# A change to a kernel

A Trainium2 kernel in Tile for eight cores. Each change is traced through the code before it is run; then its result is given, and at the end why.

## The inputs

From the reference program:

~~~python
D_MODEL = 1024
BATCH = 1
SEQ = 512
DEPTH = 2
N_MEM = 256
EPS = 1e-6
MOBA_HEADS = 8
MOBA_HEAD_DIM = 64
MOBA_BLOCK = 256
MOBA_TOPK = 3
MOBA_Q_CHUNK = 64
A_WIDTH = MOBA_HEADS * MOBA_HEAD_DIM
POOL_WINDOWS = (2, 4, 8, 16)
POOL_GROUP = 128
POOL_WIDTH = POOL_GROUP * len(POOL_WINDOWS)
EV_IN = 3 * A_WIDTH + POOL_WIDTH
EV_MIX = A_WIDTH + POOL_WIDTH
SGU_GROUPS = 4
SGU_GROUP = 128
SGU_CHUNK = 128
SGU_WIDTH = SGU_GROUPS * SGU_GROUP
DN_HEADS = 4
DN_HEAD_DIM = 128
DN_WIDTH = DN_HEADS * DN_HEAD_DIM
DN_CONV = 4
DN_CHUNK = 64
OD_SPLITS = [2 * SGU_WIDTH, 2 * SGU_WIDTH + 3 * DN_WIDTH,
             2 * SGU_WIDTH + 4 * DN_WIDTH, 2 * SGU_WIDTH + 4 * DN_WIDTH + DN_HEADS]
OD_IN = 2 * SGU_WIDTH + 4 * DN_WIDTH + 2 * DN_HEADS
OD_MIX = SGU_WIDTH + DN_WIDTH
XATTN_HEADS = 4
XATTN_HEAD_DIM = D_MODEL // XATTN_HEADS
D_FF = 256 * ((8 * D_MODEL // 3 + 255) // 256)
FFN_CONV = 3
N_EVEN = (DEPTH + 1) // 2
N_ODD = DEPTH // 2
~~~

The reference program's inputs, by name, type and shape, before any split over the cores:

~~~text
x: bfloat16 [1, 512, 1024]
mem: bfloat16 [1, 256, 1024]
mem_norm: bfloat16 [1024]
norm_mix: bfloat16 [2, 1024]
norm_xattn: bfloat16 [2, 1024]
norm_ffn: bfloat16 [2, 1024]
ev_w_in: bfloat16 [1, 1024, 2048]
pool_w: bfloat16 [1, 4, 128, 128]
pool_scale: bfloat16 [1, 512]
ev_w_out: bfloat16 [1, 1024, 1024]
od_w_in: bfloat16 [1, 1024, 3080]
sgu_ln_g: bfloat16 [1, 512]
sgu_ln_b: bfloat16 [1, 512]
sgu_w: bfloat16 [1, 4, 128, 128]
sgu_b: bfloat16 [1, 4, 128]
dn_conv: bfloat16 [1, 4, 1536]
dn_a_log: bfloat16 [1, 4]
dn_dt_bias: bfloat16 [1, 4]
dn_norm_g: bfloat16 [1, 128]
od_w_out: bfloat16 [1, 1024, 1024]
xattn_wq: bfloat16 [2, 1024, 1024]
xattn_wkv: bfloat16 [2, 1024, 2048]
xattn_wo: bfloat16 [2, 1024, 1024]
ffn_w_up: bfloat16 [2, 1024, 5632]
ffn_conv: bfloat16 [2, 3, 5632]
ffn_w_down: bfloat16 [2, 2816, 1024]
final_norm: bfloat16 [1024]
~~~

## The kernel

This version passes the check below. Parts that the changes do not touch are left out, as marked.

~~~python
import numpy as np
import ml_dtypes
from concourse import mybir
import concourse.bass as bass
BF = mybir.dt.bfloat16
F32 = mybir.dt.float32
F16 = mybir.dt.float16
AF = mybir.ActivationFunctionType
ALU = mybir.AluOpType
AX = mybir.AxisListType
EPS = 1e-6
ALL8 = ("core_a", "core_b", "hbm")
G8 = [list(range(8))]
DBG = None
def input_shard_spec():
    return {"ffn_w_down": (None, ALL8, None)}
def _consts():
    i = np.arange(128)
    ident = np.eye(128)
    ones = np.ones((128, 128))
    bias = np.where(i[None, :] <= i[:, None], 0.0, -1e30)
    sl = (i[:, None] > i[None, :]) * 1.0
    su = (i[:, None] < i[None, :]) * 1.0
    ui = (i[:, None] <= i[None, :]) * 1.0
# ... lines 25 to 36 left out
def kernel(tc, ins, outs):
# ... lines 38 to 43 left out
    V, S, P, T = nc.vector, nc.scalar, nc.gpsimd, nc.tensor
    with tc.sbuf_pool(name="cst", bufs=1) as cp, tc.sbuf_pool(name="wk", bufs=1) as wp, \
# ... lines 46 to 58 left out
        NS = mybir.DependencyInfo(mybir.DependencyClass.NoSync, mybir.DependencyReason.DATA)
        SY = mybir.DependencyInfo(mybir.DependencyClass.Sync, mybir.DependencyReason.DATA)
        LNEXP, SILU, GELU = "natural_log_exp_and_others", "silu_and_others", "gelu_apprx_tanh_and_others"
        def after(a, b, kind=NS):
            tc.add_manual_dep(a.ins, b.ins.name, kind, reason="order")
        def preload(name, prev=None):
            p = S.preload_act_table_set(name)
            if prev is not None:
                after(p, prev)
            return p
        wz = cp.tile([128, 512], BF, name="wz")
        V.memset(wz[:], 0.0)
        pwarm = pp.tile([128, 512], F32, name="pwarm", tag="warm", bufs=1)
        def warm(n):
            for _ in range(n):
                T.matmul(pwarm[:], lhsT=wz[:, 0:128], rhs=wz[:], start=True, stop=True)
        def psf(name):
            return pp.tile([128, 512], F32, name=name, tag="ps", bufs=7)
        def psb(name):
            return pp.tile([128, 1024], BF, name=name, tag="ps", bufs=7)
        def psh(name):
            return pp.tile([128, 1024], F16, name=name, tag="ps", bufs=7)
# ... lines 81 to 83 left out
        gall = cp.tile([16, 128], BF, name="gall")
        cb = cp.tile([128, 3, 128], BF, name="cb")
        sl_(out=cb[:], in_=cb_d[:].rearrange("p (a n) -> p a n", a=3))
        sl_(out=gall[:, :], in_=ins["norm_mix"][:, :].rearrange("l (k f) -> (l k) f", f=128))
        identb, onesb, mbias = [cb[:, k, :] for k in range(3)]
        xnat = [wp.tile([128, 2, 1024], BF, name=f"xnat{t}", tag=f"pay{t}", bufs=1) for t in range(2)]
# ... lines 90 to 93 left out
        wa = ep.tile([128, 8, 128], BF, name="wa")
        wb = ep.tile([128, 8, 128], BF, name="wb")
# ... lines 96 to 100 left out
        cf = cp.tile([128, 2, 128], F32, name="cf")
        ld(out=cf[:], in_=cf_d[:].rearrange("p (a n) -> p a n", a=2))
        uif, idf = cf[:, 0, :], cf[:, 1, :]
        memn = ep.tile([128, 2, 1024], BF, name="memn")
        ld(out=memn[:], in_=ins["mem"][0].rearrange("(t p) n -> p t n", p=128))
        NG = 74
        galb = cp.tile([NG, 128], BF, name="galb")
        gl(out=galb[0:8, :], in_=ins["mem_norm"][:].rearrange("(k f) -> k f", f=128))
        gl(out=galb[73:74, :], in_=ins["pool_scale"][:, bass.ds(gp_hd * 128, 128)])
        pw = ep.tile([64, 128], BF, name="pw")
        pwf = ins["pool_w"][0].rearrange("g c d -> (g c) d")
        gl(out=pw[:], in_=pwf[bass.ds(g64, 64), :])
        band = cp.tile([128, 3, 128], F16, name="band")
# ... lines 114 to 125 left out
        def load_wkv(l):
            w = ep.tile([128, 8, 256], BF, name=f"wkv{l}")
            src = ins["xattn_wkv"][l].rearrange("(k p) n -> p k n", p=128)
            ld(out=w[:, :, 0:128], in_=src[:, :, bass.ds(pid * 128, 128)])
            ld(out=w[:, :, 128:256], in_=src[:, :, bass.ds(pid * 128 + 1024, 128)])
            wkv.append(w)
        load_wkv(0)
        evo = wp.tile([128, 2, 1024], BF, name="evo", tag="ag0", bufs=1)
        evo_p, wo_a = evo[:, 0, :], evo[0:64, 1, :]
        ld(out=evo_p, in_=ins["ev_w_out"][0][bass.ds(hd * 128 + 512, 128), :])
        wo_m0 = cp.tile([128, 1024], F16, name="wo_m0")
        ld(out=wo_a, in_=ins["ev_w_out"][0][bass.ds(c64, 64), :])
        chh = cp.tile([128, 4, 128], F16, name="chh")
        ld(out=chh[:], in_=ch_d[:].rearrange("p (a n) -> p a n", a=4))
        ident, ones, nsl, ui = [chh[:, k, :] for k in range(4)]
        xown = wp.tile([64, 1024], BF, name="xown", tag="act", bufs=1)
# ... lines 142 to 144 left out
        def load_xattn(l):
            wq[l] = cp.tile([128, 8, 1024], BF, name=f"wq{l}", tag="wq", bufs=1)
            wox[l] = cp.tile([128, 8, 1024], BF, name=f"wox{l}", tag="wox", bufs=1)
            r = []
            for k in range(0, 8, 2):
                r.append(ld(out=wq[l][:, k:k + 2, :], in_=ins["xattn_wq"][l].rearrange("(k p) n -> p k n", p=128)[:, k:k + 2, :]))
            for k in range(0, 8, 2):
                r.append(ld(out=wox[l][:, k:k + 2, :], in_=ins["xattn_wo"][l].rearrange("(k p) n -> p k n", p=128)[:, k:k + 2, :]))
            return r
        wup, wdn = [None, None], [None, None]
        def load_ffn(l):
            wup[l] = cp.tile([128, 8, 2, 352], BF, name=f"wup{l}", tag="wup", bufs=1)
            wdn[l] = cp.tile([128, 3, 1024], BF, name=f"wdn{l}", tag="wdn", bufs=1)
            src = ins["ffn_w_up"][l].rearrange("(k p) n -> p k n", p=128)
            r = []
            for q in range(2):
                r.append(ld(out=wup[l][:, :, q, :], in_=src[:, :, bass.ds(pid * 352 + 2816 * q, 352)]))
            r.append(ld(out=wdn[l][:, 0:2, :], in_=ins["ffn_w_down"][l][0:256, :].rearrange("(k p) n -> p k n", p=128)))
            r.append(ld(out=wdn[l][0:96, 2, :], in_=ins["ffn_w_down"][l][256:352, :]))
            return r
        fcr = cp.tile([12, 352], BF, name="fcr")
        ld(out=fcr[:], in_=ins["ffn_conv"][:, :, :].rearrange("l j (q n) -> (l j q) n", q=2)[:, bass.ds(pid * 352, 352)])
        load_xattn(0)
        epst = cp.tile([128, 3], F32, name="epst")
        V.memset(epst[:, 0:1], EPS)
        V.memset(epst[:, 1:2], 4 * EPS)
        V.memset(epst[:, 2:3], -float(np.log(16.0)))
        gcol = cp.tile([128, 16 + NG], F32, name="gcol")
        warm(8)
        pg = psb("pg")
        T.transpose(pg[:, 0:16], gall[:, :], identb[0:16, 0:16])
        V.tensor_copy(gcol[:, 0:16], pg[:, 0:16])
        G_MIX = 0
        G_MEM, G_XA, G_FF, G_FIN, G_DNC, G_DNP, G_DNG, G_PS = [16 + z for z in (0, 8, 24, 40, 48, 60, 72, 73)]
        def rsqrt_act(out, in_, scale):
            S.activation(out, in_, AF.Ln, scale=scale, bias=epst[0:out.shape[0], 0:1])
            return S.activation(out, out, AF.Exp, scale=-0.5)
        ssx = ep.tile([128, 4], F32, name="ssx")
        def sqx(t):
            junk = wp.tile([128, 1024], BF, name="junkx", tag="y", bufs=4)
            return S.activation(junk[:], xnat[t // 2][:, t % 2, :], AF.Square, accum_out=ssx[:, t:t + 1])
# ... lines 186 to 192 left out
        xT = [wp.tile([128, 4, 512], BF, name=f"xT{a}", tag=f"rc{a}", bufs=1) for a in range(2)]
        for b in range(4):
            (S.copy if b == 2 else V.tensor_copy)(xT[b // 2][:, 2 * (b % 2):2 * (b % 2) + 2, :].rearrange("p a n -> p (a n)"), psx[b][:])
        wah, wal, wbh, wbl = [ep.tile([128, 8, 128], F16, name=n) for n in ("wah", "wal", "wbh", "wbl")]
# ... lines 197 to 205 left out
        rsb = wp.tile([128, 4, 128], F32, name="rsb", tag="y", bufs=4)
        V.tensor_copy(rsb[:], ssx[:].unsqueeze(2).to_broadcast([128, 4, 128]))
        qs8 = cp.tile([128, 1], F32, name="qs8")
        V.memset(qs8[0:64, :], 0.125)
        V.memset(qs8[64:128, :], 1.0)
        ssm = ep.tile([128, 2], F32, name="ssm")
        RB = wp.tile([128, 512], F32, name="RB", tag="y", bufs=4)
        pwT = ep.tile([128, 64], F16, name="pwT")
        P.tensor_copy(wo_m0[0:64, :], wo_a)
        memT = ep.tile([128, 8, 256], F16, name="memT")
        memL = ep.tile([128, 8, 256], F16, name="memL")
        qv = ep.tile([128, 512], F32, name="qv")
        kp = ep.tile([128, 512], F32, name="kp")
        pqv, pkp = psf("pqv"), psf("pkp")
        WS = (((wah, wal), pqv), ((wbh, wbl), pkp))
        def main_mm(k, ws, ps):
            for j in range(2):
                T.matmul(ps[:], lhsT=ws[j][:, k, :], rhs=xT[k // 4][:, k % 4, :], start=(k + j == 0), stop=(k + j == 8))
# ... lines 224 to 247 left out
        st = ep.tile([128, 4, 4], F32, name="st")
# ... lines 249 to 260 left out
        vp = ep.tile([128, 4, 2, 64], F16, name="vp")
        vpl = ep.tile([128, 4, 2, 64], F16, name="vpl")
        fl = lambda a: a.rearrange("p a b c -> p (a b c)")
        pes = []
        for z, (i, n, pS) in enumerate(pSs):
            V.reduce_max(st[:, i, 1:2], pS[:, 0:n], axis=AX.X, negate=True)
            pe = ep.tile([128, 512], F16, name="pe", bufs=4)
# ... lines 268 to 276 left out
        def mem_k(l, part):
            if part == 0:
                kvs[l] = psf("pk")
            pk = kvs[l]
            for k in range(8):
                T.matmul(pk[:, 0:256], lhsT=wkv[l][:, k, 0:128], rhs=(memT, memL)[part][:, k, :], start=(k + part == 0), stop=(k == 7 and part == 1 - l))
        def mem_v(l):
            pk, pv_ = kvs[l], psf("pv_")
            if l == 0:
                rsm = wp.tile([128, 2, 128], F32, name="rsm", tag="rsm", bufs=1)
# ... lines 287 to 293 left out
            KT = F32 if l == 0 else F16
            ks = ep.tile([128, 256], KT, name=f"ks{l}")
            vs_ = ep.tile([128, 256], F16, name=f"vs_{l}")
# ... lines 297 to 300 left out
        def mem_send(l):
            KT, ks, vs_ = kvs[l]
            kt = cp.tile([128, 8, 256], KT, name=f"kt{l}")
            vt = cp.tile([128, 8, 256], F16, name=f"vt{l}")
            with tc.collective(replica_groups=G8, shared_outs=[kt[:], vt[:]], sems=2, stream="kv") as cc:
                i1 = cc.remote_dma_broadcast_einops(kt[:], ks[:], remote_sem=cc.sems[0], repeat="R p f -> S p R f")
                i2 = cc.remote_dma_broadcast_einops(vt[:], vs_[:], remote_sem=cc.sems[1], repeat="R p f -> S p R f")
                cc.wait_inc(cc.sems[0], i1, acquire=[kt[:]])
                cc.wait_inc(cc.sems[1], i2, acquire=[vt[:]])
            kv.append((kt, vt))
        RBm = ep.tile([128, 256], F32, name="RBm")
        mix = ep.tile([128, 512], F16, name="mix")
        pmix = psf("pmix")
        pTss = []
        def att_T(z):
            (i, n, pS), pe = pSs[z], pes[z]
            pT = psh("pT")
            for j in range(i + 1):
                T.transpose(pT[:, 128 * j:128 * j + 128], pe[:, 128 * j:128 * j + 128], ident)
            pTs = ep.tile([128, 512], F16, name="pTs", bufs=2)
            V.tensor_copy(pTs[:, 0:n], pT[:, 0:n])
            pTss.append(pTs)
        def att_O(z):
            i, n, pS = pSs[z]
            for j in range(i + 1):
                for y, vv in enumerate((vp, vpl)):
                    T.matmul(pmix[0:64, 128 * i:128 * i + 128], lhsT=vv[:, j, 0, :], rhs=pTss[z][:, 128 * j:128 * j + 128], start=(j + y == 0), stop=(j == i and y == 1))
# ... lines 328 to 356 left out
        for t in range(2):
            junk = wp.tile([128, 1024], BF, name="junkm", tag="y", bufs=4)
            S.activation(junk[:], memn[:, t, :], AF.Square, accum_out=ssm[:, t:t + 1])
        rsqrt_act(ssm[:], ssm[:], 1.0 / 1024)
        h = wp.tile([128, 512], F32, name="h_in", tag="h", bufs=3)
        S.copy(h[:], px[:, 0:512])
        def lastpool():
            return next(i for i in reversed(nc.cur_bb.bb.instructions) if i.engine == mybir.EngineType.Pool)
        cnt = [0]
        lastev = [None]
        def evac(out, in_):
            cnt[0] += 1
            lastev[0] = S.copy(out, in_) if cnt[0] % 2 else V.tensor_copy(out, in_)
        def H(hf):
            return slice(256 * hf, 256 * hf + 256)
        def proj_exchange(parts, nm, pre=None):
            pay = [wp.tile([128, 8, 256], F16, name=f"pay{a}" + nm, tag=f"pay{a}", bufs=1) for a in range(2)]
            rc = [wp.tile([128, 8, 256], F16, name=f"rc{a}" + nm, tag=f"rc{a}", bufs=1) for a in range(2)]
# ... lines 375 to 390 left out
        def gather(srcs, nm, dt=F16, extra=None):
            ev = [wp.tile([128, 8, 256], dt, name=f"ag{a}" + nm, tag=f"ag{a}", bufs=1) for a in range(2)]
            if extra is not None:
                srcs, ev = srcs + [extra[0]], ev + [extra[1]]
            n = len(ev)
            with tc.collective(replica_groups=G8, shared_outs=[e[:] for e in ev], sems=n) as cc:
                inc = [cc.remote_dma_broadcast_einops(ev[a][:], srcs[a], remote_sem=cc.sems[a], repeat="R p f -> S p R f") for a in range(n)]
                for a in range(n):
                    cc.wait_inc(cc.sems[a], inc[a], acquire=[ev[a][:]])
            return ev
        def r3(ap):
            return ap.rearrange("p (k t) -> p k t", t=64)
        def bc(col, hf):
            return gcol[:, col + 4 * hf:col + 4 * hf + 4].unsqueeze(2).to_broadcast([128, 4, 64])
        def b4t(ap):
            return ap.unsqueeze(1).to_broadcast([128, 4, 64])
        last = [None]
        def add_partials(rc, hprev, nm):
            pss = []
            for a in range(2):
                ps = psf("psum" + nm)
                T.matmul(ps[:, 0:256], lhsT=idf, rhs=hprev[:, H(a)], start=True, stop=False)
                pss.append(ps)
            for a in range(2):
                for r in range(8):
                    T.matmul(pss[a][:, 0:256], lhsT=ident, rhs=rc[a][:, r, :], start=False, stop=(r == 7))
            return [ps[:, 0:256] for ps in pss]
        def save(hs, nm, prev):
            h = wp.tile([128, 512], F32, name="h" + nm, tag="h", bufs=3)
            for a in range(2):
                after(V.tensor_copy(h[:, H(a)], hs[a]), prev)
            if DBG: DBG({"m0": "h_mix0"}.get(nm, "h_" + nm), h[:])
            return h
        def squares(hs, nm):
            sq = [wp.tile([128, 256], BF, name=f"sq{a}" + nm, tag=f"sq{a}", bufs=2) for a in range(2)]
            for a in range(2):
                S.activation(sq[a][:], hs[a], AF.Square)
            return sq
        def stats(sq, nm, bias=None):
            pm = psf("pm" + nm)
            for k in range(8):
                T.matmul(pm[:, 0:64], lhsT=onesb, rhs=sq[k // 4][:, 64 * (k % 4):64 * (k % 4) + 64], start=(k == 0), stop=(k == 7))
            rs = wp.tile([128, 64], F32, name="rs" + nm, tag="rs", bufs=2)
            S.activation(rs[:], pm[:, 0:64], AF.Ln, scale=1.0 / 1024, bias=epst[:, 0:1])
            last[0] = S.activation(rs[:], rs[:], AF.Exp, scale=-0.5, bias=0.0 if bias is None else bias)
            return rs
        lastq = [None]
        def xattn(l, hs, hnm):
            nm = f"x{l}"
            xh = wp.tile([128, 512], F16, name="xh" + nm, tag="xh", bufs=1)
            sq = squares(hs, nm)
            if l == 0:
                xgf = wp.tile([128, 512], F32, name="xgf" + nm, tag="xgn", bufs=2)
                xl = wp.tile([128, 512], F16, name="xl" + nm, tag="xl", bufs=1)
# ... lines 445 to 456 left out
            qT = wp.tile([128, 512], F32 if l == 0 else F16, name="qT" + nm, tag="qT", bufs=1)
            pscs = [psf("psc0"), psf("psc1")]
            def qmm(a):
                for ft in range(4):
                    for k in range(8):
                        for j, xx in enumerate(xin):
                            T.matmul(pqs[a][:, 64 * ft:64 * ft + 64], lhsT=wq[l][:, k, 128 * (4 * a + ft):128 * (4 * a + ft) + 128], rhs=xx[:, 64 * k:64 * k + 64], start=(k + j == 0), stop=(k == 7 and j == len(xin) - 1))
            sx = wp.tile([128, 8], F32, name="sx" + nm, tag="sx", bufs=2)
            pe = wp.tile([128, 512], F16, name="pex" + nm, tag="pex", bufs=2)
            def smm(a):
                V.tensor_tensor(r3(qT[:, H(a)]), r3(pqs[a][:, 0:256]), b4t(rs[:]), op=ALU.mult)
                for b in range(2):
                    o = pscs[a][64 * b:64 * b + 64, 0:256]
                    for j in range(2):
                        f = 2 * (2 * a + b) + j
                        T.matmul(o, lhsT=qT[:, 64 * f:64 * f + 64], rhs=kt[:, f, :], start=(j == 0), stop=(j == 1))
                V.reduce_max(sx[:, 2 + a:3 + a], pscs[a][:, 0:256], axis=AX.X, negate=True)
                lastq[0] = S.activation(pe[:, H(a)], pscs[a][:, 0:256], AF.Exp, bias=sx[:, 2 + a:3 + a], accum_out=sx[:, 4 + a:5 + a])
                V.reciprocal(sx[:, 6 + a:7 + a], sx[:, 4 + a:5 + a])
                V.tensor_scalar(pe[:, H(a)], pe[:, H(a)], sx[:, 6 + a:7 + a], None, op0=ALU.mult)
            pTs = [wp.tile([128, 256], F16, name=f"pTs{a}" + nm, tag=f"pTsx{a}", bufs=1) for a in range(2)]
            oT = wp.tile([128, 512], F16, name="oT" + nm, tag="oT", bufs=2)
            def tmm(a):
                pT = psh("pTx")
                for m in range(2):
                    T.transpose(pT[:, 128 * m:128 * m + 128], pe[:, 256 * a + 128 * m:256 * a + 128 * m + 128], ident)
                V.tensor_copy(pTs[a][:], pT[:, 0:256])
            def vmm(a):
                po = psf("pox")
                for fl_ in range(4):
                    b, f = fl_ // 2, 4 * a + fl_
                    for m in range(2):
                        T.matmul(po[:, 64 * fl_:64 * fl_ + 64], lhsT=vt[:, f, 128 * m:128 * m + 128], rhs=pTs[a][:, 128 * m + 64 * b:128 * m + 64 * b + 64], start=(m == 0), stop=(m == 1))
                S.copy(oT[:, H(a)], po[:, 0:256])
# ... lines 491 to 508 left out
        def norm_T(hs, gofs, nm, hnm=None, final=False):
            sq = squares(hs, nm)
            xg = wp.tile([128, 512], F32, name="xgn" + nm, tag="xgn", bufs=2)
# ... lines 512 to 515 left out
            xn = wp.tile([128, 512], F16, name="xn" + nm, tag="xn", bufs=2)
# ... lines 517 to 523 left out
            for a in range(2):
                xn = wp.tile([128, 256], F16, name=f"xn{a}" + nm, tag=f"xnh{a}", bufs=1)
# ... lines 526 to 538 left out
        fcol = cp.tile([128, 3, 12], F32, name="fcol")
        TW = (128, 128, 96)
# ... lines 541 to 546 left out
        def lm(**kw):
            m2loads.append(ld(**kw))
        odw = ins["od_w_in"][0].rearrange("(k p) n -> p k n", p=128)
        wqkv = cp.tile([128, 8, 384], BF, name="wqkv")
        wgu = cp.tile([128, 8, 128], BF, name="wgu")
        wvs = cp.tile([128, 8, 64], BF, name="wvs")
        wba = cp.tile([128, 8, 8], BF, name="wba")
        oneh = cp.tile([128, 4], F32, name="oneh")
        oneh_d = nc.inline_tensor(np.eye(4, dtype=np.float32), name="oneh")
        wo_m1 = cp.tile([128, 1024], BF, name="wo_m1")
        sguw = cp.tile([128, 128], BF, name="sguw")
        sgub = cp.tile([1, 128], BF, name="sgub")
        lng = cp.tile([128, 2, 64], BF, name="lng")
        dsc = cp.tile([128, 2, 4], BF, name="dsc")
# ... lines 561 to 578 left out
        def ag_rhs(ev, k):
            return ev[k // 4][:, :, 64 * (k % 4):64 * (k % 4) + 64]
        def p8(ap):
            return ap.rearrange("p (r t) -> p r t", r=8)
        def ffn(l, ev, nm):
            act = wp.tile([128, 3, 512], F16, name="act" + nm, tag="act", bufs=1)
            ys = {}
            def up(i, q, pu, ks):
                m = TW[i]
                for k in ks:
                    mm = T.matmul(p8(pu[0:m, :]), lhsT=wup[l][:, k, q, 128 * i:128 * i + m], rhs=ag_rhs(ev, k), start=(k == 0), stop=(k == 7))
                return mm
            def conv(i, q, pu):
                m = TW[i]
                y = wp.tile([128, 512], F32, name="y" + nm, tag="y", bufs=4)
                y2 = wp.tile([128, 512], F16, name="y2" + nm, tag="y2", bufs=4)
                c = lambda j: fcol[0:m, i, l * 6 + j * 2 + q:l * 6 + j * 2 + q + 1]
                P.memset(y[0:m, 0:2], 0.0)
                S.activation(y[0:m, 2:512], pu[0:m, 0:510], AF.Copy, scale=c(0))
                V.scalar_tensor_tensor(y[0:m, 1:512], pu[0:m, 0:511], c(1), y[0:m, 1:512], op0=ALU.mult, op1=ALU.add)
                V.scalar_tensor_tensor(y2[0:m, :], pu[0:m, :], c(2), y[0:m, :], op0=ALU.mult, op1=ALU.add)
                ys[(i, q)] = y2
            def glu(i):
                m = TW[i]
                sg = wp.tile([128, 512], F16, name="sg" + nm, tag="sg", bufs=2)
                ls = S.activation(sg[0:m, :], ys[(i, 0)][0:m, :], AF.Silu)
                V.tensor_tensor(act[0:m, i, :], sg[0:m, :], ys[(i, 1)][0:m, :], op=ALU.mult)
                return ls
# ... lines 607 to 648 left out
        dp = dpc.__enter__()
        xn, h = norm_T(hs, G_MIX + 8, "m1", "f0")
        sb = dp.tile([128, 7, 4], F32, name="sb")
        bb, xa, t1, t2, xm, al, dt_ = [sb[:, k, :] for k in range(7)]
        bg = dp.tile([128, 8], F32, name="bg")
        ebg = dp.tile([128, 8, 8], F32, name="ebg")
# ... lines 655 to 664 left out
        S.activation(t1, t1, AF.Exp, scale=-1.0)
        e0 = S.activation(t2, t2, AF.Ln, bias=1.0)
        plG = preload(GELU, e0)
        V.tensor_scalar(xm, xa, 0.0, None, op0=ALU.max)
        V.tensor_scalar(t1, t1, 1.0, None, op0=ALU.add)
        V.reciprocal(bg[:, 0:4], t1)
        V.tensor_tensor(xm, xm, t2, op=ALU.add)
# ... lines 672 to 674 left out
        dg = dp.tile([128, 3, 4, 128], F16, name="dg")
# ... lines 676 to 679 left out
        raw = dp.tile([128, 3, 515], F16, name="raw")
        P.memset(raw[:, :, 0:3], 0.0)
        lnq = dp.tile([128, 2], F32, name="lnq")
        V.memset(lnq[:, 0:1], -0.5 * float(np.log(128.0)))
        V.memset(lnq[:, 1:2], 0.0)
        qkvT = dp.tile([128, 3, 512], F16, name="qkvT")
        pjs, sqk = {}, {}
        def proj(q, ks=range(8)):
            if 0 in ks:
                pjs[q] = psf("pj")
            pj = pjs[q]
            for k in ks:
                T.matmul(p8(pj[:]), lhsT=wqkv[:, k, 128 * q:128 * q + 128], rhs=ag_rhs(ev, k), start=(k == 0), stop=(k == 7))
            if 7 not in ks:
                return
            S.copy(raw[:, q, 3:515], pj[:])
        def conv4(q, pl_):
            pcv = psf("pcv")
            for j in range(4):
                T.matmul(pcv[:], lhsT=dg[:, q, j, :], rhs=raw[:, q, j:j + 512], start=(j == 0), stop=(j == 3))
            th = wp.tile([128, 512], F32, name="th", tag="y", bufs=4)
            t_ = S.activation(th[:], pcv[:], AF.Tanh, scale=0.5)
            after(t_, pl_)
            if q < 2:
                sqk[q] = wp.tile([128, 512], BF, name=f"sqk{q}", tag="y", bufs=4)
            V.scalar_tensor_tensor(qkvT[:, q, :], th[:], 1.0, pcv[:], op0=ALU.add, op1=ALU.mult)
            if q < 2:
                V.tensor_tensor(sqk[q][:], qkvT[:, q, :], qkvT[:, q, :], op=ALU.mult)
            return t_
        r4 = lambda a: a.rearrange("p (i n) -> p i n", i=4)
        r2 = lambda a: a.rearrange("p (i n) -> p i n", i=2)
        b4 = lambda m: m.unsqueeze(1).to_broadcast([128, 4, 128])
# ... lines 712 to 715 left out
        bsel = dp.tile([128, 4, 2, 4], F32, name="bsel")
        sel = dp.tile([128, 4, 2], F32, name="sel")
        for p in range(2):
            hp = slice(64 * p, 64 * p + 64)
            for z in range(2):
                V.tensor_tensor(bsel[hp, :, z, :], ebg[hp, :, 4 * z:4 * z + 4].rearrange("p (i two) e -> p two i e", two=2)[:, p], oneh[hp, :].unsqueeze(1).to_broadcast([64, 4, 4]), op=ALU.mult)
        rd = V.tensor_reduce(sel[:], bsel[:], axis=AX.X, op=ALU.add)
        ldf = load_ffn(1)
        for d in load_xattn(1) + ldf[0:2]:
            after(d, rd, SY)
        beta, gg = sel[:, :, 0], sel[:, :, 1]
        sm = dp.tile([128, 7, 4], F32, name="sm")
        gc, egc, bgc, dlast, lastg, elast, bh = [sm[:, k, :] for k in range(7)]
        V.tensor_scalar(bh, beta, 0.5, None, op0=ALU.mult)
        ghalf = dp.tile([64, 1], F32, name="ghalf")
        V.tensor_scalar(ghalf[:], gcol[0:64, G_DNG:G_DNG + 1], 0.5, None, op0=ALU.mult)
        gbc = wp.tile([128, 4, 128], F32, name="gbc", tag="y", bufs=4)
        V.tensor_copy(gbc[:], gg.unsqueeze(2).to_broadcast([128, 4, 128]))
        gu = dp.tile([128, 512], F32, name="gu")
        vs = dp.tile([128, 4, 64], F32, name="vs")
        proj(0, range(4, 8))
        conv4(1, plG)
        pgc, pR = psf("pgc"), psf("pR")
        T.matmul(pgc[:, 0:4], lhsT=uif, rhs=gg, start=True, stop=True)
# ... lines 740 to 743 left out
        V.tensor_tensor(dlast, lastg, gc, op=ALU.subtract)
        dec = dp.tile([128, 3, 512], F32, name="dec")
# ... lines 746 to 750 left out
        set1 = []
        def lx(ins_, pl_=None):
            after(ins_, set1[-1] if set1 else pl)
            set1.append(ins_)
        m0 = dp.tile([128, 512], F32, name="m0")
        m1 = dp.tile([128, 512], F32, name="m1")
        rqh = dp.tile([128, 2, 512], F16, name="rqh")
        qn = dp.tile([128, 512], F16, name="qn")
        kn = dp.tile([128, 512], F16, name="kn")
        qd = dp.tile([128, 512], F16, name="qd")
        pns, rqk = {}, {}
        def norm_mm(q):
            pns[q] = psf("pn")
            T.matmul(pns[q][:], lhsT=onesb, rhs=sqk[q][:], start=True, stop=True)
        pgu, pvs = psf("pgu"), psf("pvs")
        def gate_mm(ks):
            for k in ks:
                T.matmul(p8(pgu[:]), lhsT=wgu[:, k, :], rhs=ag_rhs(ev, k), start=(k == 0), stop=(k == 7))
        def vs_mm(rs_):
            for r in rs_:
                o = pvs[64 * (r % 2):64 * (r % 2) + 64, 128 * (r // 2):128 * (r // 2) + 64]
                for k in range(8):
                    mm = T.matmul(o, lhsT=ev[k // 4][:, r, 64 * (k % 4):64 * (k % 4) + 64], rhs=wvs[:, k, :], start=(k == 0), stop=(k == 7))
            return mm
# ... lines 775 to 779 left out
        for q in (1, 0):
            rqk[q] = wp.tile([128, 512], F32, name=f"rqk{q}", tag="y", bufs=4)
# ... lines 782 to 785 left out
            if q:
                for i in range(4):
                    sl = slice(128 * i, 128 * i + 128)
                    V.scalar_tensor_tensor(m0[:, sl], dec[:, 0, sl], beta[:, i:i + 1], nsl, op0=ALU.mult, op1=ALU.mult)
            V.tensor_tensor((kn if q else qn)[:], qkvT[:, q, :], rqh[:, q, :], op=ALU.mult)
        lx(S.activation(egc, gc, AF.Exp))
        V.tensor_tensor(bgc, beta, egc, op=ALU.mult)
        lx(S.activation(dlast, dlast, AF.Exp))
        lx(S.activation(elast, lastg, AF.Exp))
        lx(S.activation(dec[:, 1, :], dec[:, 1, :], AF.Exp))
        P.tensor_tensor(r4(m1[:]), r4(dec[:, 1, :]), b4(ui), op=ALU.mult)
        expR = dp.tile([128, 512], F16, name="expR")
        lx(S.activation(expR[:], pR[:], AF.Exp))
        def ht(nm, a):
            return dp.tile([128, 256], F16, name=f"{nm}_{a}", tag=f"{nm[0:2]}{a}", bufs=2)
# ... lines 801 to 809 left out
        for a in range(2):
# ... lines 811 to 815 left out
            X[a] = ht("Xx0", a)
            V.tensor_tensor(r2(X[a][:]), r2(Pm[a][:]), b2(ident), op=ALU.add)
        plG2 = preload(GELU)
        after(plG2, set1[-1])
        tv = conv4(2, plG2)
        gv_ = S.activation(vs[:], pvs[:].rearrange("p (t n) -> p t n", t=4)[:, :, 0:64], AF.Gelu_apprx_tanh)
        after(gv_, plG2)
        plT = preload(LNEXP, tv)
        after(plT, gv_)
        bst = dp.tile([128, 4, 6], F32, name="bst")
        lst = dp.tile([128, 4, 2], F32, name="lst")
        for t in range(4):
            V.bn_stats(bst[:, t, :], vs[:, t, :])
            V.bn_aggr(lst[:, t, :], bst[:, t, :])
        gst = dp.tile([128, 8, 8], F32, name="gst")
# ... lines 831 to 833 left out
        kvb = dp.tile([128, 4, 2, 128], F16, name="kvb")
        kd = dp.tile([128, 512], F16, name="kd")
        qkT = dp.tile([128, 512], F16, name="qkT")
        kb = lambda c: c.unsqueeze(2).to_broadcast([128, 4, 128])
        def fill(n):
            if n == 1:
                pqk = psf("pqk")
                for i in range(4):
                    sl = slice(128 * i, 128 * i + 128)
                    T.matmul(pqk[:, sl], lhsT=kn[:, sl], rhs=qn[:, sl], start=True, stop=True)
                V.tensor_tensor(qkT[:], pqk[:], m1[:], op=ALU.mult)
                P.tensor_tensor(qd[:], qn[:], expR[:], op=ALU.mult)
            elif n == 0:
                pkn = psh("pkn")
                for i in range(4):
                    sl = slice(128 * i, 128 * i + 128)
                    T.transpose(pkn[:, sl], kn[:, sl], ident)
                knn = dp.tile([128, 512], F16, name="knn")
                S.copy(knn[:], pkn[:, 0:512])
                P.tensor_tensor(kvb[:, :, 1, :], r4(knn[:]), kb(bgc), op=ALU.mult)
                P.tensor_tensor(r4(kd[:]), r4(knn[:]), kb(dlast), op=ALU.mult)
            elif n == 3:
                pst = psb("pst")
                T.transpose(pst[:, 0:128], sguw[:], identb)
                V.tensor_tensor(wsT[:], pst[:, 0:128], ui, op=ALU.mult)
            elif n == 2:
                pvn = psh("pvn")
                for i in range(4):
                    sl = slice(128 * i, 128 * i + 128)
                    T.transpose(pvn[:, sl], qkvT[:, 2, sl], ident)
                vnn = dp.tile([128, 512], F16, name="vnn")
                S.copy(vnn[:], pvn[:, 0:512])
                P.tensor_tensor(kvb[:, :, 0, :], r4(vnn[:]), kb(bh), op=ALU.mult)
            if n < 4:
                gate_mm(range(2 * n, 2 * n + 2))
        wsT = dp.tile([128, 128], F16, name="wsT")
        mix2 = dp.tile([128, 512], F16, name="mix2")
        sl2 = lambda i: slice(128 * i, 128 * i + 128)
        sge = [None]
        def sgu_stats():
            sg_ = dp.tile([128, 4, 4], F32, name="sg_")
            ssum = dp.tile([128, 2, 4, 8], F32, name="ssum")
            def fold(src, w):
                z = ssum[:, w]
                P.tensor_tensor(z, src[:, 0:4], src[:, 4:8], op=ALU.add)
                P.tensor_tensor(z[:, 0:2], z[:, 0:2], z[:, 2:4], op=ALU.add)
                P.tensor_tensor(z[:, 0], z[:, 0], z[:, 1], op=ALU.add)
                return z[:, 0, :].rearrange("p (t s) -> p s t", s=2)
            sums = fold(gst[:], 0)
            P.tensor_scalar(sg_[:, 0, :], sums[:, 0], 0.125, None, op0=ALU.mult)
            dm = dp.tile([128, 8, 8], F32, name="dm")
            dmt = dm[:].rearrange("p r (t s) -> p r t s", s=2)
            gv = gst[:].rearrange("p r (t s) -> p r t s", s=2)
            P.tensor_tensor(dmt[:, :, :, 0], gv[:, :, :, 0], sg_[:, 0, :].unsqueeze(1).to_broadcast([128, 8, 4]), op=ALU.subtract)
            P.tensor_tensor(dmt[:, :, :, 1], dmt[:, :, :, 0], dmt[:, :, :, 0], op=ALU.mult)
            dsum = fold(dm[:], 1)
            P.tensor_tensor(sg_[:, 1, :], sums[:, 1], dsum[:, 1], op=ALU.add)
            after(S.activation(sg_[:, 3, :], sg_[:, 1, :], AF.Ln, scale=0.125, bias=epst[:, 0:1]), plT)
            sge[0] = S.activation(sg_[:, 3, :], sg_[:, 3, :], AF.Exp, scale=-0.5)
            vh = dp.tile([128, 4, 64], F32, name="vh")
            bt = lambda c: c.unsqueeze(2).to_broadcast([128, 4, 64])
            bn = lambda c: c.unsqueeze(1).to_broadcast([128, 4, 64])
            P.tensor_tensor(vh[:], vs[:], bt(sg_[:, 0, :]), op=ALU.subtract)
            P.tensor_tensor(vh[:], vh[:], bt(sg_[:, 3, :]), op=ALU.mult)
            P.tensor_tensor(vh[:], vh[:], bn(lng[:, 0, :]), op=ALU.mult)
            P.tensor_tensor(vb[:], vh[:], bn(lng[:, 1, :]), op=ALU.add)
        vb = dp.tile([128, 4, 64], F16, name="vb")
        for stp in range(6):
            p1s, p2s = [], []
            for a in range(2):
# ... lines 904 to 909 left out
                Q2 = ht(f"Qm{stp + 1}", a)
                (V.tensor_copy if stp < 2 else S.copy)(Q2[:], p2[:, 0:256])
                Qm[a] = Q2
                if stp < 5:
                    P2 = ht(f"Pm{stp + 1}", a)
                    V.tensor_copy(P2[:], p2[:, 256:512])
                    Pm[a] = P2
            if stp == 2:
                sgu_stats()
            fill(stp)
            for a in range(2):
                p3 = psf("p3")
                for i in range(2):
                    T.matmul(p3[:, sl2(i)], lhsT=ident, rhs=X[a][:, sl2(i)], start=True, stop=False)
                    T.matmul(p3[:, sl2(i)], lhsT=Qm[a][:, sl2(i)], rhs=X[a][:, sl2(i)], start=False, stop=True)
                X2 = ht(f"Xx{stp + 1}", a)
                (S.copy if a == 0 else V.tensor_copy)(X2[:], p3[:, 0:256])
                X[a] = X2
        def sgu_mm():
            psg = psf("psg")
            for t in range(4):
                o = psg[64:128, 128 * t:128 * t + 128]
                T.matmul(o, lhsT=vb[:, t, :], rhs=wsT[:], start=True, stop=False)
                T.matmul(o, lhsT=onesb[0:1, 0:64], rhs=sgub[:], start=False, stop=True)
            V.tensor_tensor(mix2[64:128, :], gu[64:128, :], psg[64:128, :], op=ALU.mult)
        def pon_mm(a):
            T.matmul(pon[:, H(a)], lhsT=onesb, rhs=osq[:, H(a)], start=True, stop=True)
            after(S.activation(ro[0:64, H(a)], pon[0:64, H(a)], AF.Ln, scale=1.0 / 128, bias=epst[0:64, 0:1]), plF)
            S.activation(ro[0:64, H(a)], ro[0:64, H(a)], AF.Exp, scale=-0.5)
            V.tensor_tensor(mix2[0:64, H(a)], t5[:, H(a)], ro[0:64, H(a)], op=ALU.mult)
        XS = lambda i: X[i // 2][:, sl2(i % 2)]
        pu_, pwn, pwT = psf("pu_"), psf("pwn"), psf("pwT")
        uh = dp.tile([128, 3, 128], F16, name="uh")
        wn = dp.tile([128, 2, 128], F16, name="wn")
        Gn = dp.tile([128, 2, 128], F16, name="Gn")
        wT = dp.tile([128, 512], F16, name="wT")
        vn = dp.tile([128, 512], F16, name="vn")
# ... lines 947 to 953 left out
        for i in range(1, 4):
            T.matmul(pwT[:, sl2(i)], lhsT=kvb[:, i, 1, :], rhs=XS(i), start=True, stop=True)
        V.tensor_copy(vn[:, 0:128], pu_[:, 0:128])
        after(S.copy(fl2(wn[:]), pwn[:, 0:256]), sge[0])
        cu = V.tensor_copy(fl2(uh[:]), pu_[:, 128:512])
        for d in ldf[2:]:
            after(d, cu, SY)
        Sb = dp.tile([128, 3, 128], F16, name="Sb")
        Sf = dp.tile([128, 2, 128], F32, name="Sf")
        poT, pon = psf("poT"), psf("pon")
        osq = wp.tile([128, 512], BF, name="osq", tag="xh", bufs=1)
        t5 = wp.tile([64, 512], F32, name="t5", tag="y", bufs=4)
        ro = wp.tile([128, 512], F32, name="ro", tag="y", bufs=4)
# ... lines 967 to 969 left out
        lw = S.copy(wT[:, 128:512], pwT[:, 128:512])
# ... lines 971 to 975 left out
        plG3 = preload(GELU, lw)
        after(plG3, sge[0])
        thg = wp.tile([128, 512], F32, name="thg", tag="y", bufs=4)
        g2 = S.activation(gu[64:128, :], pgu[64:128, :], AF.Gelu_apprx_tanh)
        after(g2, plG3)
        g1 = S.activation(thg[0:64, :], pgu[0:64, :], AF.Tanh, scale=0.5)
        after(g1, plG3)
        plF = preload(LNEXP, g1)
        after(plF, g2)
        V.scalar_tensor_tensor(thg[0:64, :], thg[0:64, :], 1.0, pgu[0:64, :], op0=ALU.add, op1=ALU.mult)
        def state_step(i):
            ps = psf("pss")
            T.matmul(ps[:, 0:128], lhsT=kd[:, 128 * i:128 * i + 128], rhs=uh[:, i - 1, :], start=True, stop=False)
            T.matmul(ps[:, 0:128], lhsT=Gn[:, i - 1, :], rhs=Sb[:, i - 1, :], start=False, stop=True)
            V.scalar_tensor_tensor(Sb[:, i, :], Sf[:, i - 1, :], elast[:, i:i + 1], ps[:, 0:128], op0=ALU.mult, op1=ALU.add)
            if i < 2:
                V.scalar_tensor_tensor(Sf[:, i, :], Sf[:, i - 1, :], elast[:, i:i + 1], ps[:, 0:128], op0=ALU.mult, op1=ALU.add)
        def vn_step(i):
            pws = psf("pws")
            T.matmul(pws[:, 0:128], lhsT=wT[:, sl2(i)], rhs=Sb[:, i - 1, :], start=True, stop=True)
            V.tensor_tensor(vn[:, sl2(i)], uh[:, i - 1, :], pws[:, 0:128], op=ALU.subtract)
        def out_step(i):
            sl = sl2(i)
            if i:
                T.matmul(poT[:, sl], lhsT=Sb[:, i - 1, :], rhs=qd[:, sl], start=True, stop=False)
            T.matmul(poT[:, sl], lhsT=vn[:, sl], rhs=qkT[:, sl], start=(i == 0), stop=True)
        def out_half(a):
            S.activation(osq[:, H(a)], poT[:, H(a)], AF.Square)
            V.scalar_tensor_tensor(t5[:, H(a)], poT[0:64, H(a)], ghalf[0:64, :], thg[0:64, H(a)], op0=ALU.mult, op1=ALU.mult)
# ... lines 1005 to 1012 left out
        sgu_mm()
# ... lines 1014 to 1017 left out
        warm(1)
        pon_mm(1)
        warm(4)
        if DBG: DBG("mix2", mix2[:])
        rc = proj_exchange([(lambda ft: wo_m1[:, 128 * ft:128 * ft + 128], mix2[:])], "m1")
        warm(3)
        hs = add_partials(rc, h, "m1")
        hs = xattn(1, hs, "m1")
        xn, h = norm_T(hs, G_FF + 8, "f1", "x1")
        preload(SILU, last[0])
# ... lines 1028 to 1031 left out
        xn, _ = norm_T(hs, G_FIN, "fin", final=True)
        fos = []
        for j in range(2):
# ... lines 1035 to 1039 left out
            fo = wp.tile([128, 256], BF, name=f"fo{j}")
# ... lines 1041 to 1050 left out
~~~

## The check

Each version is built for the chip and then run in the instruction-level simulator with its race detector on. The run must end, and the outputs must be finite and agree with the reference within bounds. A version can fail by a data race, a semaphore race, a deadlock, NaN or inf, wrong values, a read of memory that it has not written, or a refusal by the build. The simulator fills memory that was never written with NaN and refuses most reads of bytes that still belong to an earlier tile. Tile gives a tile its slot at its first write; tiles of one tag take their slots in the order in which the code first writes them, while other ready work may be reordered; a deadlock over slots is found when the kernel is built.

## Change 1, to the kernel above

~~~diff
--- before.py
+++ after.py
@@ -165,7 +165,8 @@
         fcr = cp.tile([12, 352], BF, name="fcr")
         ld(out=fcr[:], in_=ins["ffn_conv"][:, :, :].rearrange("l j (q n) -> (l j q) n", q=2)[:, bass.ds(pid * 352, 352)])
         load_xattn(0)
-        epst = cp.tile([128, 3], F32, name="epst")
+        epst = cp.tile([128, 4], F32, name="epst")
+        V.memset(epst[:, 3:4], 40.0)
         V.memset(epst[:, 0:1], EPS)
         V.memset(epst[:, 1:2], 4 * EPS)
         V.memset(epst[:, 2:3], -float(np.log(16.0)))
@@ -693,11 +694,31 @@
             if 7 not in ks:
                 return
             S.copy(raw[:, q, 3:515], pj[:])
+        def sigmoid(out, silus, gelus):
+            for d, y in gelus:
+                P.tensor_scalar(y, y, -25.0, None, op0=ALU.max)
+            for d, x in silus:
+                b = epst[0:d.shape[0], 3:4]
+                S.activation(d, x, AF.Relu, bias=b)
+                S.activation(d, d, AF.Exp, scale=-1.0, bias=b)
+            for d, y in gelus:
+                S.activation(d, y, AF.Exp, scale=-GS)
+            S.activation(out, out, AF.Ln, bias=1.0)
+            return S.activation(out, out, AF.Exp, scale=-1.0)
+        def cubic(dst, src, w):
+            S.activation(dst, src, AF.Square)
+            V.tensor_scalar(dst, dst, 0.044715, 1.0, op0=ALU.mult, op1=ALU.add)
+            V.tensor_tensor(dst, dst, src, op=ALU.mult)
+        GS = 2.0 * float(np.sqrt(2.0 / np.pi))
         def conv4(q, pl_):
             pcv = psf("pcv")
             for j in range(4):
                 T.matmul(pcv[:], lhsT=dg[:, q, j, :], rhs=raw[:, q, j:j + 512], start=(j == 0), stop=(j == 3))
             th = wp.tile([128, 512], F32, name="th", tag="y", bufs=4)
+            if q == 2:
+                t_ = sigmoid(th[:], [(th[:], pcv[:])], [])
+                V.tensor_tensor(qkvT[:, q, :], th[:], pcv[:], op=ALU.mult)
+                return t_
             t_ = S.activation(th[:], pcv[:], AF.Tanh, scale=0.5)
             after(t_, pl_)
             if q < 2:
@@ -725,10 +746,7 @@
             after(d, rd, SY)
         beta, gg = sel[:, :, 0], sel[:, :, 1]
         sm = dp.tile([128, 7, 4], F32, name="sm")
-        gc, egc, bgc, dlast, lastg, elast, bh = [sm[:, k, :] for k in range(7)]
-        V.tensor_scalar(bh, beta, 0.5, None, op0=ALU.mult)
-        ghalf = dp.tile([64, 1], F32, name="ghalf")
-        V.tensor_scalar(ghalf[:], gcol[0:64, G_DNG:G_DNG + 1], 0.5, None, op0=ALU.mult)
+        gc, egc, bgc, dlast, lastg, elast, _ = [sm[:, k, :] for k in range(7)]
         gbc = wp.tile([128, 4, 128], F32, name="gbc", tag="y", bufs=4)
         V.tensor_copy(gbc[:], gg.unsqueeze(2).to_broadcast([128, 4, 128]))
         gu = dp.tile([128, 512], F32, name="gu")
@@ -793,7 +811,6 @@
         lx(S.activation(dlast, dlast, AF.Exp))
         lx(S.activation(elast, lastg, AF.Exp))
         lx(S.activation(dec[:, 1, :], dec[:, 1, :], AF.Exp))
-        P.tensor_tensor(r4(m1[:]), r4(dec[:, 1, :]), b4(ui), op=ALU.mult)
         expR = dp.tile([128, 512], F16, name="expR")
         lx(S.activation(expR[:], pR[:], AF.Exp))
         def ht(nm, a):
@@ -807,6 +824,11 @@
             Qm[a] = ht("Qm0", a)
             V.tensor_tensor(Qm[a][:], pkk[:, 0:256], m0[:, H(a)], op=ALU.mult)
         vs_mm(range(4, 8))
+        pv64 = pvs[:].rearrange("p (t n) -> p t n", t=4)[:, :, 0:64]
+        sv = wp.tile([128, 4, 64], F32, name="sv", tag="y", bufs=4)
+        cubic(vs[:], pv64, 64)
+        sigmoid(sv[:], [], [(sv[:], vs[:])])
+        V.tensor_tensor(vs[:], sv[:], pv64, op=ALU.mult)
         for a in range(2):
             pQt = psh("pQt")
             for i in range(2):
@@ -815,13 +837,7 @@
             V.tensor_copy(Pm[a][:], pQt[:, 0:256])
             X[a] = ht("Xx0", a)
             V.tensor_tensor(r2(X[a][:]), r2(Pm[a][:]), b2(ident), op=ALU.add)
-        plG2 = preload(GELU)
-        after(plG2, set1[-1])
-        tv = conv4(2, plG2)
-        gv_ = S.activation(vs[:], pvs[:].rearrange("p (t n) -> p t n", t=4)[:, :, 0:64], AF.Gelu_apprx_tanh)
-        after(gv_, plG2)
-        plT = preload(LNEXP, tv)
-        after(plT, gv_)
+        conv4(2, None)
         bst = dp.tile([128, 4, 6], F32, name="bst")
         lst = dp.tile([128, 4, 2], F32, name="lst")
         for t in range(4):
@@ -837,6 +853,7 @@
         kb = lambda c: c.unsqueeze(2).to_broadcast([128, 4, 128])
         def fill(n):
             if n == 1:
+                P.tensor_tensor(r4(m1[:]), r4(dec[:, 1, :]), b4(ui), op=ALU.mult)
                 pqk = psf("pqk")
                 for i in range(4):
                     sl = slice(128 * i, 128 * i + 128)
@@ -863,13 +880,18 @@
                     T.transpose(pvn[:, sl], qkvT[:, 2, sl], ident)
                 vnn = dp.tile([128, 512], F16, name="vnn")
                 S.copy(vnn[:], pvn[:, 0:512])
-                P.tensor_tensor(kvb[:, :, 0, :], r4(vnn[:]), kb(bh), op=ALU.mult)
+                P.tensor_tensor(kvb[:, :, 0, :], r4(vnn[:]), kb(beta), op=ALU.mult)
             if n < 4:
                 gate_mm(range(2 * n, 2 * n + 2))
         wsT = dp.tile([128, 128], F16, name="wsT")
         mix2 = dp.tile([128, 512], F16, name="mix2")
         sl2 = lambda i: slice(128 * i, 128 * i + 128)
         sge = [None]
+        def gate_acts():
+            gsg = wp.tile([128, 512], F32, name="gsg", tag="y", bufs=4)
+            cubic(gu[64:128, :], pgu[64:128, :], 512)
+            sigmoid(gsg[:], [(gsg[0:64, :], pgu[0:64, :])], [(gsg[64:128, :], gu[64:128, :])])
+            V.tensor_tensor(gu[:], gsg[:], pgu[:], op=ALU.mult)
         def sgu_stats():
             sg_ = dp.tile([128, 4, 4], F32, name="sg_")
             ssum = dp.tile([128, 2, 4, 8], F32, name="ssum")
@@ -888,7 +910,7 @@
             P.tensor_tensor(dmt[:, :, :, 1], dmt[:, :, :, 0], dmt[:, :, :, 0], op=ALU.mult)
             dsum = fold(dm[:], 1)
             P.tensor_tensor(sg_[:, 1, :], sums[:, 1], dsum[:, 1], op=ALU.add)
-            after(S.activation(sg_[:, 3, :], sg_[:, 1, :], AF.Ln, scale=0.125, bias=epst[:, 0:1]), plT)
+            S.activation(sg_[:, 3, :], sg_[:, 1, :], AF.Ln, scale=0.125, bias=epst[:, 0:1])
             sge[0] = S.activation(sg_[:, 3, :], sg_[:, 3, :], AF.Exp, scale=-0.5)
             vh = dp.tile([128, 4, 64], F32, name="vh")
             bt = lambda c: c.unsqueeze(2).to_broadcast([128, 4, 64])
@@ -917,6 +939,8 @@
             if stp == 2:
                 sgu_stats()
             fill(stp)
+            if stp == 3:
+                gate_acts()
             for a in range(2):
                 p3 = psf("p3")
                 for i in range(2):
@@ -927,14 +951,13 @@
                 X[a] = X2
         def sgu_mm():
             psg = psf("psg")
+            T.matmul(psg[64:128, :].rearrange("p (t n) -> p t n", t=4), lhsT=onesb[0:1, 0:64], rhs=sgub[:].unsqueeze(1).to_broadcast([1, 4, 128]), start=True, stop=False)
             for t in range(4):
-                o = psg[64:128, 128 * t:128 * t + 128]
-                T.matmul(o, lhsT=vb[:, t, :], rhs=wsT[:], start=True, stop=False)
-                T.matmul(o, lhsT=onesb[0:1, 0:64], rhs=sgub[:], start=False, stop=True)
+                T.matmul(psg[64:128, 128 * t:128 * t + 128], lhsT=vb[:, t, :], rhs=wsT[:], start=False, stop=(t == 3))
             V.tensor_tensor(mix2[64:128, :], gu[64:128, :], psg[64:128, :], op=ALU.mult)
         def pon_mm(a):
             T.matmul(pon[:, H(a)], lhsT=onesb, rhs=osq[:, H(a)], start=True, stop=True)
-            after(S.activation(ro[0:64, H(a)], pon[0:64, H(a)], AF.Ln, scale=1.0 / 128, bias=epst[0:64, 0:1]), plF)
+            S.activation(ro[0:64, H(a)], pon[0:64, H(a)], AF.Ln, scale=1.0 / 128, bias=epst[0:64, 0:1])
             S.activation(ro[0:64, H(a)], ro[0:64, H(a)], AF.Exp, scale=-0.5)
             V.tensor_tensor(mix2[0:64, H(a)], t5[:, H(a)], ro[0:64, H(a)], op=ALU.mult)
         XS = lambda i: X[i // 2][:, sl2(i % 2)]
@@ -960,29 +983,19 @@
             after(d, cu, SY)
         Sb = dp.tile([128, 3, 128], F16, name="Sb")
         Sf = dp.tile([128, 2, 128], F32, name="Sf")
-        poT, pon = psf("poT"), psf("pon")
+        poTs, pon = [psf("poT"), None], psf("pon")
         osq = wp.tile([128, 512], BF, name="osq", tag="xh", bufs=1)
         t5 = wp.tile([64, 512], F32, name="t5", tag="y", bufs=4)
         ro = wp.tile([128, 512], F32, name="ro", tag="y", bufs=4)
         pss = psf("pss")
         T.matmul(pss[:, 0:128], lhsT=kd[:, 0:128], rhs=vn[:, 0:128], start=True, stop=True)
         V.tensor_copy(Sb[:, 0, :], pss[:, 0:128])
-        lw = S.copy(wT[:, 128:512], pwT[:, 128:512])
+        S.copy(wT[:, 128:512], pwT[:, 128:512])
         pG = psf("pG")
         for i in range(2):
             T.matmul(pG[:, sl2(i)], lhsT=wn[:, i, :], rhs=kd[:, 128 + 128 * i:256 + 128 * i], start=True, stop=True)
         V.tensor_scalar(fl2(Gn[:]), pG[:, 0:256], -1.0, None, op0=ALU.mult)
         V.tensor_copy(Sf[:, 0, :], pss[:, 0:128])
-        plG3 = preload(GELU, lw)
-        after(plG3, sge[0])
-        thg = wp.tile([128, 512], F32, name="thg", tag="y", bufs=4)
-        g2 = S.activation(gu[64:128, :], pgu[64:128, :], AF.Gelu_apprx_tanh)
-        after(g2, plG3)
-        g1 = S.activation(thg[0:64, :], pgu[0:64, :], AF.Tanh, scale=0.5)
-        after(g1, plG3)
-        plF = preload(LNEXP, g1)
-        after(plF, g2)
-        V.scalar_tensor_tensor(thg[0:64, :], thg[0:64, :], 1.0, pgu[0:64, :], op0=ALU.add, op1=ALU.mult)
         def state_step(i):
             ps = psf("pss")
             T.matmul(ps[:, 0:128], lhsT=kd[:, 128 * i:128 * i + 128], rhs=uh[:, i - 1, :], start=True, stop=False)
@@ -996,12 +1009,16 @@
             V.tensor_tensor(vn[:, sl2(i)], uh[:, i - 1, :], pws[:, 0:128], op=ALU.subtract)
         def out_step(i):
             sl = sl2(i)
+            if i == 2:
+                poTs[1] = psf("poT")
+            poT = poTs[i // 2]
             if i:
                 T.matmul(poT[:, sl], lhsT=Sb[:, i - 1, :], rhs=qd[:, sl], start=True, stop=False)
             T.matmul(poT[:, sl], lhsT=vn[:, sl], rhs=qkT[:, sl], start=(i == 0), stop=True)
         def out_half(a):
+            poT = poTs[a]
             S.activation(osq[:, H(a)], poT[:, H(a)], AF.Square)
-            V.scalar_tensor_tensor(t5[:, H(a)], poT[0:64, H(a)], ghalf[0:64, :], thg[0:64, H(a)], op0=ALU.mult, op1=ALU.mult)
+            V.scalar_tensor_tensor(t5[:, H(a)], poT[0:64, H(a)], gcol[0:64, G_DNG:G_DNG + 1], gu[0:64, H(a)], op0=ALU.mult, op1=ALU.mult)
         state_step(1)
         vn_step(1)
         out_step(0)
@@ -1010,12 +1027,11 @@
         out_step(1)
         out_half(0)
         vn_step(3)
-        sgu_mm()
         out_step(2)
         pon_mm(0)
         out_step(3)
         out_half(1)
-        warm(1)
+        sgu_mm()
         pon_mm(1)
         warm(4)
         if DBG: DBG("mix2", mix2[:])
~~~

### Trace

1. Hunks in order.
 - `epst` grows to 4 columns; column 3 holds 40.0.
 - `sigmoid`, `cubic` and `GS` are new; `conv4(2)` uses `sigmoid` on a tag "y" tile.
 - `bh` and `ghalf` go.
 - The Pool write of `m1` moves into `fill(1)`.
 - `vs` is made by `cubic` and `sigmoid` through new tile `sv` (tag "y"), before the `pQt` loop; `plG2`, `tv`, `gv_`, `plT` go.
 - `kvb` uses `beta`.
 - `gate_acts` is new (`gsg`, tag "y"), called at `stp == 3`.
 - `sgu_mm` writes its bias first over the whole `psg` row and moves later; `warm(1)` goes.
 - `poT` becomes two PSUM tiles.
 - `thg`, `plG3`, `plF` go; `out_half` reads `gcol` and `gu[0:64]`.

2. Silu arithmetic. `AF.Relu, bias=b` gives max(x+40, 0). `AF.Exp, scale=-1.0, bias=b` gives exp(40 − that), which is exp(−x), capped at e^40 ≈ 2.4e17. `AF.Ln, bias=1.0` gives at most 40, and the last Exp gives 1/(1+e^−x). Does anything overflow? For large positive x the first Exp tends to 0, Ln(1) = 0 and the result is 1. Near 40 an fp32 step is 3.8e-6, so rounding is small. No inf or NaN arises.

3. Gelu arithmetic. `cubic` forms (1 + 0.044715 s²)·s in `dst`. `P.tensor_scalar(y, y, -25.0, None, op0=ALU.max)` bounds it below, so the exponent is at most 1.596·25 ≈ 39.9. sigmoid(2√(2/π)·y) times s is exactly the tanh-form gelu. The negative tail loses only a factor near e^−40. `GS` is assigned below `sigmoid`, but it is read only when `sigmoid` is called, after line-order execution has set it.

4. Constant factors. Formerly `qkvT[:, 2]` held (tanh+1)·x = 2·silu(x), with `bh` = beta/2. Now it holds silu(x) and uses `kb(beta)`; the product is unchanged. `beta` is `sel[:, :, 0]`, shape [128,4] with stride 2, and `unsqueeze(2).to_broadcast([128, 4, 128])` accepts it. For q = 0, 1 the tanh form remains. The output gate was 0.5·g·2·silu; now it is `gcol[0:64, G_DNG]` times `gu[0:64]` = silu. The factors agree, and both `bh` and `ghalf` have lost every printed reader.

5. `vs` data. `vs_mm` writes r = 0 at rows 0–63, columns 0–63; r = 1 at rows 64–127, same columns; r = 7 at rows 64–127, columns 384–447. The view `pv64` takes columns 0–63 of each 128, so it reads only written columns once all eight r are done. `vs_mm(range(4, 8))` precedes it; the call for r = 0–3 is in left-out lines. The old gelu read the identical view after the same calls, and no call was removed. `cubic` writes `vs`, Pool clamps it in SBUF, ScalarE makes `sv`, and VectorE writes `vs` with one PSUM input. These are legal operands, and Tile orders each by data.

6. `gate_acts`. Is `pgu` complete at the call? `fill(0)` does k 0,1; `fill(1)` 2,3; `fill(2)` 4,5; `fill(3)` 6,7 with stop. The call comes after `fill(stp)` at 3, so all 8 k are in. `gsg[0:64]` comes from the silu list, and its bias `epst[0:64, 3:4]` starts at the same partition. `gsg[64:128]` comes from the gelu list. So `Ln` over `gsg[:]` sees both halves written. `gu[64:128]` is written by Square before being read; `gu[0:64]` is first written by the last `V.tensor_tensor(gu[:], ...)`, before `out_half` and `sgu_mm`. GpSimd touches only `gu`, never PSUM, which the Trainium skill's PSUM page forbids it to do.

7. `m1`. Its writer now stands at the head of `fill(1)`, and its printed reader `V.tensor_tensor(qkT[:], pqk[:], m1[:], ...)` follows in the same branch. `dec[:, 1, :]` was finished by the `lx` Exp and no printed later line rewrites it. Lines 801 to 809 are partly unseen; what is printed there uses `m0`.

8. Tag "y" slots, 4 of them. Late order of first writes is `rqk1`, `rqk0`, `sv`, `th` (q = 2), `gsg`, `t5`, `ro`. Could `sv` wait on something later than itself? Earlier `th`, `sqk`, `gbc` and `rqk` end at instructions issued above. `sv` ends at the `vs` product, `th` at the `qkvT` product, `gsg` at the `gu` product. Every slot is released by code before the next claimant needs it, and `t5` with `ro` still leave two slots. No cycle forms. `sv` is 1024 bytes per partition against 2048 for the others, so the tag does not grow.

9. PSUM tag "ps", 7 slots. `pgu` and `pvs` are released earlier than before, easing the loop. After the loop the printed order is `pu_`, `pwn`, `pwT`, `pss`, `pG`, step tiles, `poT`[0], more step tiles, `poT`[1], `pon`, `psg`. At the end `poT`[1], `pon`, `psg` and at most `poT`[0] are long-lived, and the step tiles end at their own VectorE reads. `poTs[1]` is created at i = 2, before `out_half(1)`. Lines 1008 and 1009 are not printed, but no step there can hold more than its own tiles.

10. `poT` columns and bits. i = 0 writes 0–127 with start; i = 1 writes 128–255 start then accumulate; `out_half(0)` reads 0–255 of tile 0. i = 2 and 3 write 256–511 of tile 1, and `H(1)` is 256–511. A start clears the bank's bits, not its data, and each earlier group is already closed.

11. `sgu_mm`. The first matmul has K = 1: lhsT [1,64], rhs [1,4,128] with a zero step, output [64,4,128], that is 512 columns, one bank. start=True clears and then sets the bits for all 512 columns in quadrants 2 and 3. The t matmuls with start=False hit set bits and add onto the bias at 128t. No second start intervenes to clear the sum. stop only at t = 3: the skill's PSUM page says last_mm has no observable effect on hardware, so there columns 0–383 are valid too. The row counts differ (K = 1 against 128); the parent already alternated just these two shapes in this bank, now with fewer switches. `wsT`, `vb` and `gu` are all written earlier.

12. Removed preloads. Relu, Exp, Ln and Square now have no ordering edge to a table load, so ready ones might move among the Tanh work. The ScalarE page says a missing function gives silent garbage, but that a compiler pass puts a load before every activation that needs one. Hoisting then costs time only. No printed line still names `plT`, `plF`, `plG2`, `plG3`, `tv`, `lw` or `thg`; `sge[0]` is still set before the `wn` copy uses it.

13. Pool queue. The new clamp at `stp == 3` stands behind `sgu_stats`, which waits for the `gst` exchange. The data of that exchange are the `vs` statistics, which no later gate feeds, so likely no core waits on a later gate.

14. Weighing. No fault was found. The riskiest new access is the zero-step bias matmul followed by start=False sums; `start=True` over all 512 columns closes it. Second is the unordered ScalarE table use. The forecast is that the version should pass.

Verdict before the run: it passes the check (chance of passing: 83 in 100).

### Result

The version passed the check.

## Why change 1 passed

A near version produced NaN or inf:

~~~text
concourse.bass_interp.WorkerFailure: Worker process crashed during simulation: 1 (exit code 1), 2 (exit code 1), 3 (exit code 1), 4 (exit code 1), 5 (exit code 1), 6 (exit code 1), 7 (exit code 1), 8 (exit code 1)
Worker 1 raised bass_rust.NonfiniteError: dt.float32@vs_1339_set:[[256, 128], [1, 256]]_acted has 6 nonfinite elements, 0.018310546875%
(The other workers' errors are in this exception's `raised`, and on stderr.)
~~~

From that version to this one:

~~~diff
--- before.py
+++ after.py
@@ -166,5 +166,6 @@
         ld(out=fcr[:], in_=ins["ffn_conv"][:, :, :].rearrange("l j (q n) -> (l j q) n", q=2)[:, bass.ds(pid * 352, 352)])
         load_xattn(0)
-        epst = cp.tile([128, 3], F32, name="epst")
+        epst = cp.tile([128, 4], F32, name="epst")
+        V.memset(epst[:, 3:4], 40.0)
         V.memset(epst[:, 0:1], EPS)
         V.memset(epst[:, 1:2], 4 * EPS)
@@ -694,8 +695,13 @@
                 return
             S.copy(raw[:, q, 3:515], pj[:])
-        def sigmoid(out, zs, last_=None):
-            for d, z, c in zs:
-                S.activation(d, z, AF.Exp, scale=-c)
-            P.tensor_scalar(out, out, 1e30, None, op0=ALU.min)
+        def sigmoid(out, silus, gelus):
+            for d, y in gelus:
+                P.tensor_scalar(y, y, -25.0, None, op0=ALU.max)
+            for d, x in silus:
+                b = epst[0:d.shape[0], 3:4]
+                S.activation(d, x, AF.Relu, bias=b)
+                S.activation(d, d, AF.Exp, scale=-1.0, bias=b)
+            for d, y in gelus:
+                S.activation(d, y, AF.Exp, scale=-GS)
             S.activation(out, out, AF.Ln, bias=1.0)
             return S.activation(out, out, AF.Exp, scale=-1.0)
@@ -711,5 +717,5 @@
             th = wp.tile([128, 512], F32, name="th", tag="y", bufs=4)
             if q == 2:
-                t_ = sigmoid(th[:], [(th[:], pcv[:], 1.0)])
+                t_ = sigmoid(th[:], [(th[:], pcv[:])], [])
                 V.tensor_tensor(qkvT[:, q, :], th[:], pcv[:], op=ALU.mult)
                 return t_
@@ -822,5 +828,5 @@
         sv = wp.tile([128, 4, 64], F32, name="sv", tag="y", bufs=4)
         cubic(vs[:], pv64, 64)
-        sigmoid(sv[:], [(sv[:], vs[:], GS)])
+        sigmoid(sv[:], [], [(sv[:], vs[:])])
         V.tensor_tensor(vs[:], sv[:], pv64, op=ALU.mult)
         for a in range(2):
@@ -885,5 +891,5 @@
             gsg = wp.tile([128, 512], F32, name="gsg", tag="y", bufs=4)
             cubic(gu[64:128, :], pgu[64:128, :], 512)
-            sigmoid(gsg[:], [(gsg[0:64, :], pgu[0:64, :], 1.0), (gsg[64:128, :], gu[64:128, :], GS)])
+            sigmoid(gsg[:], [(gsg[0:64, :], pgu[0:64, :])], [(gsg[64:128, :], gu[64:128, :])])
             V.tensor_tensor(gu[:], gsg[:], pgu[:], op=ALU.mult)
         def sgu_stats():
~~~

The easiest place to break was the range of the exponentials in the new `sigmoid`. It builds 1/(1+e^−z) as exp(−ln(1+exp(−z))), so a large negative z can overflow the first Exp.

The near version wrote `S.activation(d, z, AF.Exp, scale=-c)` with nothing bounding z, and only afterwards `P.tensor_scalar(out, out, 1e30, None, op0=ALU.min)`. That minimum comes one instruction too late. The message reports 6 nonfinite elements in a float32 ScalarE result of 128 by 256 elements, and `vs[:, t, :]` over four t is exactly 256 wide. The name begins `vs_`, which fits the tile `vs`. ScalarE touches `vs` in two printed instructions: the Square in `cubic`, which overflows only for an input near 1.8e19, and the first Exp of the `sv` call, which overflows fp32 once its argument passes about 88. An input a little below −10 already brings the scaled cubic there, so the message points to that Exp, although it does not print the function.

In the passing version `P.tensor_scalar(y, y, -25.0, None, op0=ALU.max)` bounds the gelu argument before Exp: 1.596 · 25 ≈ 39.9. For silu, `AF.Relu, bias=b` followed by `AF.Exp, scale=-1.0, bias=b` caps the exponent at 40. Both stay finite, and Ln and the last Exp follow safely.

The deciding rule comes from the message: the simulator stops on a nonfinite result of a ScalarE activation, even one that a later instruction would clamp.

The trace in hindsight. The forecast was right. Steps 2 and 3 decided it: they bounded both exponents, at 40 and about 39.9, before the first Exp, and the near version's failure is the absence of the gelu bound of step 3; the message does not test the silu bound. One detail of step 8 is false: the `sqk` tiles of tag "y", 512 bf16 elements wide, also take 1024 bytes per partition, not 2048; its conclusion that the tag does not grow stands. Step 5 rested partly on the left-out call of `vs_mm` for r = 0 to 3, step 7 on lines 801 to 809, step 9 on the two unprinted lines among the state steps, and step 13 on the `gst` exchange, which is not printed. Step 12 leaned on a compiler pass placing table loads; the simulator run does not settle table timing or contents on the chip. The result settles the doubts about `psg` accumulation, the two `poT` tiles and slot order as far as the build and the simulator check them.

To carry over. When a sigmoid or gelu is rebuilt from Exp and Ln, check that the argument is bounded before the first Exp; a minimum applied to its result is too late, because the checker rejects a nonfinite result of the ScalarE activation itself.
